# A change to a kernel

A Trainium2 kernel in raw Bass. Each change is traced through the code before it is run; then its result is given, and at the end why.

## The inputs

From the reference program:

~~~python
D_MODEL = 1024
BATCH = 1
SEQ = 512
DEPTH = 1
DEC_BATCH = 8
DEC_SEQ = 8
PAST_LEN = 2048
PAGE_SIZE = 128
N_HEADS = 8
HEAD_DIM = 128
HD_ATT = N_HEADS * HEAD_DIM
ATT_SCALE = HEAD_DIM ** -0.5
N_IDX_HEADS = 8
IDX_DIM = 64
IDX_SCALE = IDX_DIM ** -0.5 * N_IDX_HEADS ** -0.5
TOPK_MAX = 256
Q_BLOCK = 32
N_BUCKETS = 32
MAX_DISTANCE = 128
CHUNK = 128
SG_GROUPS = 8
SG_GROUP_DIM = 128
D_SG = SG_GROUPS * SG_GROUP_DIM
D_FF = 2816
CONV_W = 3
EPS = 1e-6
IN_SPLIT_SIZES = (HD_ATT, HD_ATT, HD_ATT, N_IDX_HEADS * IDX_DIM, N_IDX_HEADS, IDX_DIM, D_SG, D_SG, D_MODEL, D_MODEL)
W_IN_COLS = sum(IN_SPLIT_SIZES)
kernel_name = 'hybrid_dsa_gmlp_convffn_step'
_drawn_inputs = setup_inputs
def setup_inputs(seed: int = 0) -> dict:
    key = jax.random.key(seed)
    ks = jax.random.split(key, 24)
    f32 = jnp.float32
    n_pages = PAST_LEN // PAGE_SIZE
    n_used = DEC_BATCH * n_pages
    n_phys = n_used + n_used // 4
    def nrm(k, shape, scale=1.0):
        return jax.random.normal(k, shape, f32) * scale
    page_table = jax.random.permutation(ks[6], n_phys)[:n_used].reshape(DEC_BATCH, n_pages).astype(jnp.int32)
    return {
        'x_prompt': nrm(ks[0], (BATCH, SEQ, D_MODEL)),
        'x_sample': nrm(ks[1], (DEC_BATCH, DEC_SEQ, D_MODEL)),
        'cache_k': nrm(ks[2], (DEPTH, n_phys, PAGE_SIZE, N_HEADS, HEAD_DIM)),
        'cache_v': nrm(ks[3], (DEPTH, n_phys, PAGE_SIZE, N_HEADS, HEAD_DIM)),
        'cache_idx_k': nrm(ks[4], (DEPTH, n_phys, PAGE_SIZE, IDX_DIM)),
        'state_ffn_conv': nrm(ks[5], (DEPTH, DEC_BATCH, CONV_W - 1, 2 * D_FF)),
        'page_table': page_table,
        'rel_bias': nrm(ks[7], (N_BUCKETS, N_HEADS), 0.5),
        'norm_mix_g': 1.0 + nrm(ks[8], (DEPTH, D_MODEL), 0.05),
        'w_in': nrm(ks[9], (DEPTH, D_MODEL, W_IN_COLS), D_MODEL ** -0.5),
        'sg_norm_g': 1.0 + nrm(ks[10], (DEPTH, D_SG), 0.05),
        'sg_w_s': nrm(ks[11], (DEPTH, SG_GROUPS, CHUNK, CHUNK), CHUNK ** -0.5),
        'sg_b': 1.0 + nrm(ks[12], (DEPTH, SG_GROUPS, CHUNK), 0.05),
        'w_branch_a': nrm(ks[13], (DEPTH, HD_ATT, D_MODEL), HD_ATT ** -0.5),
        'w_branch_b': nrm(ks[14], (DEPTH, D_SG, D_MODEL), D_SG ** -0.5),
        'w_out': nrm(ks[15], (DEPTH, D_MODEL, D_MODEL), D_MODEL ** -0.5),
        'norm_ffn_g': 1.0 + nrm(ks[16], (DEPTH, D_MODEL), 0.05),
        'w_up': nrm(ks[17], (DEPTH, D_MODEL, 2 * D_FF), D_MODEL ** -0.5),
        'ffn_conv_w': nrm(ks[18], (DEPTH, CONV_W, 2 * D_FF), CONV_W ** -0.5),
        'ffn_conv_b': nrm(ks[19], (DEPTH, 2 * D_FF), 0.01),
        'w_down': nrm(ks[20], (DEPTH, D_FF, D_MODEL), D_FF ** -0.5),
        'norm_final_g': 1.0 + nrm(ks[21], (D_MODEL,), 0.05),
    }
def setup_inputs(seed=0):
    import zlib
    import numpy as np
    out = dict(_drawn_inputs(seed))
    spreads = {}
    factors = {'sg_b': 3.138, 'ffn_conv_b': 8.0}
    for name, (base, spread) in spreads.items():
        noise = np.random.default_rng([zlib.crc32(name.encode()), seed]).standard_normal(out[name].shape)
        drawn = base * np.exp(spread * noise) if base else spread * noise
        out[name] = jnp.asarray(drawn.astype(out[name].dtype))
    for name, factor in factors.items():
        out[name] = (out[name] * factor).astype(out[name].dtype)
    return out
~~~

## The kernel

This version passes the check below. Parts that the changes do not touch are left out, as marked.

~~~python
import math
from contextlib import ExitStack
import numpy as np
import concourse.bass as bass
from concourse import mybir
F32 = mybir.dt.float32
F32R = mybir.dt.float32r
I32 = mybir.dt.int32
ALU = mybir.AluOpType
ACT = mybir.ActivationFunctionType
AX_X = mybir.AxisListType.X
P = 128
D = 1024
KT = D // P
TP = 512
NB_, NS = 8, 8
# ... lines 17 to 19 left out
R = 5
H, HD = 8, 128
IDX = 64
PAGE, NPAGES = 128, 16
# ... lines 24 to 31 left out
EPS = 1e-6
# ... lines 33 to 37 left out
BIASW = 384
# ... lines 39 to 89 left out
def hybrid_kernel(nc, x_prompt, x_sample, cache_k, cache_v, cache_idx_k, state_ffn_conv, page_table, rel_bias,
# ... lines 91 to 103 left out
        def add(self, *name):
            self.slots[name] = (self.fills, self.fills % self.banks, self.fills // self.banks)
            self.fills += 1
    class Pairs:
        def __init__(self):
            self.uses, self.at, self.slots = [0, 0], 0, {}
        def add(self, *name, at=None):
            at = self.at if at is None else at
            self.slots[name] = (at, self.uses[at])
# ... lines 113 to 118 stand in the diff
            + [('gb', c) for c in range(4, 8)] + [('su', c) for c in range(6)] + rows(2, 3)
            + [('su', c) for c in range(6, 8)])
    side_at, todo = {}, list(side)
    def steps(tile):
        return KT if tile[0] == 'sv' else 2 * KT
# ... lines 124 to 135 left out
    for place in places:
        n = quota(place)
        whole = place[:3] if place[0] == 'K' else place
        side_at.setdefault(whole, [])
        part_at[place] = []
        while n and todo:
            m = min(n, steps(todo[0]) - step)
            part_at[place].append((todo[0], step, step + m))
            n, step = n - m, step + m
            if step == steps(todo[0]):
# ... lines 146 to 161 stand in the diff
    for r in range(1, 4):
        for h in range(H):
            single.add('ps', r, h)
# ... lines 165 to 267 left out
    with ctx:
        def at(name, off, words, dt=F32, rows=P):
            return nc.alloc_sbuf_tensor_at(name, [rows, words], dt, offset=ARENA + 4 * off)
        def blocks(a, n):
            return a.rearrange("p (n c) -> p n c", n=n)
        BLK = KT * T
# ... lines 274 to 288 left out
        ST = at("ST", o_st, 120)
        VT = at("VT", o_vt, 200)
        ones = at("ones", o_ones, P)
        PTAB = at("PTAB", o_ptab, NB_ * NPAGES, I32, 1)
# ... lines 293 to 298 left out
        R2 = at("R2", o_r2, 4608)
# ... lines 300 to 317 left out
        xn1 = Act("xn1", o_xh, o_xl)
        xn2 = Act("xn2", o_xl, o_x)
# ... lines 320 to 324 left out
        xT0 = blocks(at("xT0", o_x, BLK)[:, :], KT)
        xT1 = blocks(at("xT1", o_xh, BLK)[:, :], KT)
        xT2 = blocks(at("xT2", o_xl, BLK)[:, :], KT)
        SQ = [blocks(at(f"SQ{i}", o, BLK)[:, :], KT) for i, o in enumerate((o_xh, o_r1, o_x))]
# ... lines 329 to 347 left out
        def const(name, rows=P):
            o, w = COFF[name]
            return CST[0:rows, o:o + w]
        ident = const('ident')
        XL = blocks(R1[:, 0:5120], 5)
        BV = blocks(R1[:, 5120:8192], H)
        RBB = blocks(R1[0:32, 8192:9216], H)
        VR = blocks(R1[:, 9216:9472], 2)
# ... lines 356 to 361 stand in the diff
        IQSW = blocks(R3[:, 1792:2048], 4)
        IKN = [R3[:, 2048 + 512 * i:2560 + 512 * i].rearrange("p (j a d) -> p j a d", j=4, a=2) for i in range(4)]
        IKT = [R3[:, 4096 + 512 * i:4608 + 512 * i] for i in range(2)]
# ... lines 365 to 367 left out
        IKNEW = blocks(ST[:, 0:32], 4)
        RLN = ST[:, 32:64]
        TMP32 = blocks(ST[:, 64:96], 4)
# ... lines 371 to 413 left out
        YO = blocks(R1[:, 0:1024 * R], R)
        MX = [ST[:, 24 + 16 * i:28 + 16 * i] for i in range(2)]
        NM = [ST[:, 28 + 16 * i:32 + 16 * i] for i in range(2)]
# ... lines 417 to 422 stand in the diff
        def S_(name):
            if name not in sems:
                sems[name] = ctx.enter_context(nc.semaphore(name))
            return sems[name]
# ... lines 427 to 435 left out
        def bank(*n):
            return PS[:, 4 + single.slots[n][1], :]
        def pbank(*n):
            return PS[:, 2 * pair.slots[n][0]:2 * pair.slots[n][0] + 2, :]
# ... lines 440 to 443 left out
        def filled(e, *n):
            if n in single.slots:
                e.wait_ge(single_filled, single.slots[n][0] + 1)
            else:
                at, use = pair.slots[n]
                e.wait_ge(pair_filled[at], use + 1)
        def drained(e, *n):
            if n in single.slots:
                e.wait_ge(single_drained[single.slots[n][1]], single.slots[n][2] + 1)
            else:
                at, use = pair.slots[n]
                e.wait_ge(pair_drained[at], use + 1)
        def claim(e, *n):
            if n in single.slots:
                _, k, use = single.slots[n]
                if use:
                    e.wait_ge(single_drained[k], use)
            else:
                k, use = pair.slots[n]
                if use:
                    e.wait_ge(pair_drained[k], use)
        def drains(*n):
            return single_drained[single.slots[n][1]] if n in single.slots else pair_drained[pair.slots[n][0]]
        def width(r):
            return P if r < 4 else TS
# ... lines 469 to 492 left out
        def chunk_words(name):
            return {'ikw': 72 * KT, 'dn': 11 * P}.get(name[0], 256 * KT)
# ... lines 495 to 501 stand in the diff
            n, c = chunks[name][0], chunk_words(name)
            e.wait_ge(S_("high_ready"), n + 1)
            e.tensor_tensor(WL[n % NW][:, 0:c], W[n % NW][:, 0:c], WH[n % NH][:, 0:c].bitcast(F32),
                            ALU.subtract).then_inc(low_count[name][0], 1)
        def down_splits(c):
            return (4 + c,) if c < 2 else (2 * c + 2, 2 * c + 3) if c < 7 else ()
        def split_after(split):
            first, seen = {}, set()
            for n, (name, tile) in enumerate(chunk_list):
# ... lines 511 to 522 left out
            def after(*tile):
                for n in first.get(tile, ()):
                    if n + 1 < len(chunk_list):
                        split(*chunk_list[n + 1][0])
# ... lines 527 to 540 left out
        def load_keys(e, G, n):
            key_freed(e, G, n)
            kp, a = n // 2, n % 2
            e.indirect_dma_start(out=KH[(n + 2) % 4], out_offset=None,
                                 in_=cache_k[0].rearrange("n (k r) h d -> (n k) (r h d)", r=2),
                                 in_offset=bass.IndirectOffsetOnAxis(ap=KROW[:, 16 * G + kp:16 * G + kp + 1], axis=0),
                                 element_offset=2 * D * a).then_inc(key_in[n % 4], 16)
        @block.sync
        def _(sp):
            w_in_v = w_in[0].rearrange("(k p) n -> p k n", p=P)
            def load_chunk(name):
                n = chunks[name][0]
                slot = n % NW
                if n >= NW:
                    chunk_used(sp, n - NW)
                kind, i = name[0], (name[1] if len(name) > 1 else 0)
                dst = blocks(W[slot][:, :], KT)
                if kind in ('iq', 'q', 'k', 'v', 'sv', 'su', 'gb', 'ga'):
                    c = COL[kind] + 256 * i
                    sp.dma_start(dst, w_in_v[:, :, c:c + 256]).then_inc(weights_in[slot], 16)
                elif kind == 'ikw':
                    d = W[slot][:, 0:576].rearrange("p (k c) -> p k c", k=KT)
                    sp.dma_start(d[:, :, 0:64], w_in_v[:, :, COL['ik']:COL['ik'] + 64]).then_inc(weights_in[slot], 16)
                    sp.dma_start(d[:, :, 64:72], w_in_v[:, :, COL['iw']:COL['iw'] + 8]).then_inc(weights_in[slot], 16)
                elif kind in ('wb', 'wa', 'out'):
                    m = {'wb': w_branch_b, 'wa': w_branch_a, 'out': w_out}[kind]
                    sp.dma_start(dst, m[0].rearrange("(k p) n -> p k n", p=P)[:, :, 256 * i:256 * i + 256])\
                        .then_inc(weights_in[slot], 16)
                elif kind == 'up':
                    u = w_up[0].rearrange("(k p) n -> p k n", p=P)
                    for a in range(2):
                        sp.dma_start(dst[:, :, 128 * a:128 * a + 128], u[:, :, FF * a + P * i:FF * a + P * i + P])\
                            .then_inc(weights_in[slot], 16)
                else:
                    c, kh = name[1:]
                    u = w_down[0].rearrange("(k p) n -> p k n", p=P)
                    sp.dma_start(blocks(W[slot][:, 0:1408], 11), u[:, 11 * kh:11 * kh + 11, P * c:P * c + P])\
                        .then_inc(weights_in[slot], 16)
            sp.dma_start(CST[:, 0:NKEPT], consts[:, 0:NKEPT]).then_inc(S_("ident_in"), 16)
# ... lines 580 to 595 stand in the diff
                             bass.AP(page_table.tensor, NPAGES * bb, [[0, 32], [4 * NPAGES, 2], [1, NPAGES]]))\
                    .then_inc(S_("rows_in"), 16)
            sp.wait_ge(S_("table_in"), 16)
            for s in range(16):
                if s >= 4:
                    for name in {4: [('q', 0), ('q', 1), ('q', 2)], 8: [('q', 3)], 12: [('k', 0)]}.get(s, ()):
                        load_chunk(name)
                    filled(sp, 't', s - 4)
                idx_pages(sp, s, 0)
                if s == 7:
# ... lines 606 to 608 left out
                    sp.dma_start(x_scr[0], xT0).then_inc(S_("x_out"), 16)
# ... lines 610 to 684 left out
            for r in range(R):
# ... lines 686 to 688 left out
                sp.dma_start(dst, YO[0:width(r), r, :]).then_inc(S_("y_stored"), 16)
            sp.wait_ge(S_("stored_sp"), 48)
            sp.wait_ge(S_("y_stored"), 16 * R)
        @block.gpsimd
        def _(pool):
            steps = [0]
            def link(ins):
                steps[0] += 1
                ins.then_inc(S_("pool_step"), 1)
                pool.wait_ge(S_("pool_step"), steps[0])
            link(pool.memset(IKPAD[64:128, 0, :], 0.0))
            link(pool.memset(IKPAD[0:64, 1, :], 0.0))
            link(pool.memset(IQB[:, :, :], 0.0))
            pool.memset(ones[:, :], 1.0).then_inc(S_("ones_set"), 1)
            pool.wait_ge(S_("ones_set"), 1)
# ... lines 704 to 709 stand in the diff
                idx_pages(pool, s, 1)
            pool.wait_ge(S_("rows_in"), 64)
            pool.wait_ge(S_("consts_in"), 16)
            link(pool.tensor_copy(RB[:, 32:64], PROW[:, :]))
            link(pool.tensor_scalar(RB[:, 32:64], RB[:, 32:64], 64.0, const('lane')[:, 0:1], ALU.mult, ALU.add))
            link(pool.tensor_copy(KROW[:, :], RB[:, 32:64]))
            drained(pool, 'bias', H - 1)
            link(pool.memset(Vn[64:128, :], 0.0))
            pool.dma_start(bias_scr, BV).then_inc(S_("bias_out"), 16)
            pool.wait_ge(S_("bias_out"), 16)
            pool.dma_start(BT, bass.AP(bias_scr.tensor, 127, [[H * BIASW - 1, P], [BIASW, H], [1, 256]]))\
                .then_inc(S_("bt_in"), 16)
            for g in range(2):
                for j in range(4):
                    for b in range(4):
                        pool.dma_start(NBr[32 * j + 8 * b:32 * j + 8 * b + 8, g, :],
                                       bass.AP(bias_scr.tensor, 127 + (4 * g + j) * BIASW,
                                               [[H * BIASW - 1, 8], [1, 136]])).then_inc(S_("nbr_in"), 16)
            drained(pool, 'ikw')
# ... lines 729 to 736 left out
            pool.memset(ST[:, 110:111], 0.0).then_inc(S_("iqb_ready"), 1)
# ... lines 738 to 748 left out
            for r in range(R):
# ... lines 750 to 753 left out
                pool.dma_start(dst, KO[r % 2][0:width(r), :]).then_inc(S_(f"k_stored{r % 2}"), 16)
# ... lines 755 to 790 left out
            pool.memset(ST[0:1, 110:111], 0.0).then_inc(S_("new_keys_ready"), 1)
# ... lines 792 to 813 left out
            for g in range(8):
                drained(pool, 'sgs', g)
                pool.tensor_tensor(obT[:, g, :], obT[:, g, :], TMPS[g % 2], ALU.mult).then_inc(S_("ob_whole"), 1)
            for c in range(8):
                drained(pool, 'wb', c)
                pool.tensor_tensor(mT[:, c, :], mT[:, c, :], TMPS[c % 2], ALU.add)\
                    .then_inc(S_("merged"), 1)
            def squares_sum(i):
                for k in range(1, 7):
                    pool.wait_ge(S_("squares_act"), (0, 4, 12)[i] + k + 1)
                    pool.tensor_tensor(SQ[i][:, 0, :], SQ[i][:, 0, :], SQ[i][:, k, :], ALU.add)\
                        .then_inc(S_("squares_summed"), 1)
                    pool.wait_ge(S_("squares_summed"), 6 * i - 6 + k)
            squares_sum(1)
            filled(pool, 'rms', 1, 1)
            pool.wait_ge(S_("stored_pool"), 48)
# ... lines 830 to 854 left out
        def _(pe):
            def done(ins, *n):
                ins.then_inc(single_filled if n in single.slots else pair_filled[pair.slots[n][0]], 1)
            def split(name, width, nk=KT):
                n = chunks[name][0]
                pe.wait_ge(*low_count[name])
                return (blocks(WH[n % NH][:, 0:nk * width], nk), blocks(WL[n % NW][:, 0:nk * width], nk))
            def products(out, wts, cols, x, k, n, tokens, first, last):
                hi, lo = wts
# ... lines 864 to 873 stand in the diff
                        last = products(ptile(*name)[0:m, a, :], wts, cols, x, k, k,
                                        slice(HALF * a, HALF * a + HALF), k == 0, k == KT - 1)
                done(last, *name)
            def column(c):
                return slice(P * (c % 2), P * (c % 2) + P)
            def rms_sum(i, k):
                if i and k == 0:
                    pe.wait_ge(S_("squares_summed"), 6 * i)
                elif i or k < 4:
                    pe.wait_ge(S_("squares_act"), (0, 4, 12)[i] + k + 1)
                else:
                    pe.wait_ge(S_("squares_dve"), k - 3)
                for a in range(2):
                    if k == 0:
                        claim(pe, 'rms', i, a)
                    last = pe.matmul(bank('rms', i, a)[:, 0:HALF], ones[:, :], SQ[i][:, k, HALF * a:HALF * a + HALF],
                                     start=(k == 0), stop=(k == KT - 1))
                    if k == KT - 1:
                        done(last, 'rms', i, a)
            def row_tile(kind, c, r, first=0, last=KT):
                hi, lo = split((kind, c), 256)
                if first == 0:
                    claim(pe, kind, c, r)
                out, t = pbank(kind, c, r)[0:width(r), 0, 0:256], slice(P * r, P * r + width(r))
# ... lines 898 to 903 left out
            def column_tile(kind, c, first=0, last=2 * KT):
                wts = split((kind, c // 2), 256)
                if first == 0:
                    claim(pe, kind, c)
                for n in range(first, last):
                    a, k = n // KT, n % KT
                    end = products(ptile(kind, c)[:, a, :], wts, column(c), xn1, k, k,
                                   slice(HALF * a, HALF * a + HALF), k == 0, k == KT - 1)
                if last == 2 * KT:
                    done(end, kind, c)
# ... lines 914 to 922 stand in the diff
                    for i in range(4):
# ... lines 924 to 945 stand in the diff
            for m in range(4):
                last = pe.matmul(bank('iqsw')[:, 64 * m:64 * m + 64], const('swap'), iqT[:, m, TP:T],
                                 start=True, stop=True)
            done(last, 'iqsw')
            drained(pe, 'ikw')
            for i, (a, b) in enumerate(((0, TP), (TP, T))):
                claim(pe, f'ikd{i}')
                done(pe.matmul(bank(f'ikd{i}')[:, 0:b - a], const('dup', 72), IKW[0:72, a:b], start=True, stop=True),
# ... lines 954 to 1145 left out
            for c in range(8):
                project3(('out', c), split(('out', c // 2), 256), column(c), mg,
                         (lambda k: pe.wait_ge(S_("mg_split"), k + 1)) if c == 0 else None)
                if c == 0:
                    pe.wait_ge(S_("state_in"), 32)
                    for q in range(2):
                        claim(pe, 'state', q)
                        for i in range(4 if q == 0 else 2):
                            n = 64 if (q, i) == (1, 1) else P
                            last = pe.transpose(bank('state', q)[:, P * i:P * i + n], SRAW[0:n, 4 * q + i, :],
                                                ident[0:n, 0:n])
                        done(last, 'state', q)
            rms_sum(1, 0)
            rms_sum(1, 7)
            for f in range(FB):
                wts = split(('up', f), 256)
                for k2 in range(2):
                    project3(('up', f, k2), wts, column(k2), xn2,
                             (lambda k: pe.wait_ge(S_("xn_ready"), 8 + k + 1)) if (f, k2) == (0, 0) else None)
            def down(c, kh):
                hi, lo = split(('dn', c, kh), P, 11)
                if kh == 0:
                    claim(pe, 'dn', c)
                for a in range(2):
                    out, t = ptile('dn', c)[:, a, :], slice(HALF * a, HALF * a + HALF)
                    for k in range(11):
# ... lines 1172 to 1174 left out
                        pe.matmul(out, hi[:, k, :], gated(n, 0)[:, t], start=(n == 0), stop=False)
# ... lines 1176 to 1181 left out
            for c, kh in DOWN:
                down(c, kh)
                if (c, kh) == (1, 1):
                    pe.wait_ge(S_("conv_rows"), FB)
                    for q in range(2):
                        claim(pe, 'ho', q)
                        for i in range(4 if q == 0 else 3):
                            n = 4 * q + i
                            src = HCP if n == 0 else HCS[:, P * (n - 1):min(P * n, 704)]
                            m = src.shape[-1]
                            last = pe.transpose(bank('ho', q)[0:m, P * i:P * i + P], src, ident)
                        done(last, 'ho', q)
            rms_sum(2, 0)
            rms_sum(2, 7)
            for q in range(2):
                pe.wait_ge(S_("xn_whole"), 20 + 4 * q)
                for r in range(R):
                    claim(pe, 'y', r, q)
                    for i in range(4):
                        last = pe.transpose(bank('y', r, q)[0:width(r), P * i:P * i + P],
                                            YN[:, 4 * q + i, P * r:P * r + width(r)], ident)
                    done(last, 'y', r, q)
        @block.scalar
        def _(act):
            def split_high(*name):
                n, value = chunks[name]
                act.wait_ge(weights_in[n % NW], value)
                if n >= NH:
                    chunk_used(act, n - NH)
                c = chunk_words(name)
                act.activation(WH[n % NH][:, 0:c], W[n % NW][:, 0:c], ACT.Copy).then_inc(S_("high_ready"), 1)
            def square(i, kind, c):
                if kind:
                    drained(act, kind, c)
                act.activation(SQ[i][:, c, :], xT[i][:, c, :], ACT.Square).then_inc(S_("squares_act"), 1)
            def root(i):
                drained(act, 'rms', i, 0)
                drained(act, 'rms', i, 1)
                act.activation(RS[i], RS[i], ACT.Sqrt).then_inc(S_("rms_root"), 1)
            def high(x, k, ready, value, signal):
                act.wait_ge(S_(ready), value)
                act.activation(x.hi_block(k), x.whole_block(k), ACT.Copy).then_inc(S_(signal), 1)
            after = split_after(split_high)
            def side_tile(*tile):
# ... lines 1226 to 1237 left out
                act.activation(dst, src, {'sv': ACT.Copy, 'su': ACT.Gelu_apprx_tanh}.get(kind, ACT.Sigmoid))\
# ... lines 1239 to 1242 left out
                for tile in side_at.get(place, ()):
                    side_tile(*tile)
            def query(c):
# ... lines 1246 to 1269 stand in the diff
            k = 0
            for r in range(1, 4):
                for h in range(H):
# ... lines 1273 to 1278 left out
            for s in range(18):
                if s < 16:
# ... lines 1281 to 1283 left out
                    act.activation(IKT[s % 2], bank('t', s), ACT.Copy).then_inc(drains('t', s), 1)
# ... lines 1285 to 1297 left out
            act.wait_ge(S_("bias_out"), 16)
            for c in range(8):
                after('k', c)
                filled(act, 'k', c)
                act.activation(halves(kT[:, c, :]), ptile('k', c), ACT.Copy).then_inc(drains('k', c), 1)
            for r in range(R):
                for q in range(2):
# ... lines 1305 to 1307 left out
                    act.activation(KO[r % 2][0:width(r), 512 * q:512 * q + 512], bank('kt', r, q)[0:width(r)],
                                   ACT.Copy).then_inc(drains('kt', r, q), 1)
            def prompt_exp(h):
                act.wait_ge(S_("max_ready"), h + 1)
                for r in range(4):
                    n, o = P * (r + 1), SP_OFF[r]
                    last = act.activation(L[h % 2][:, o:o + n], L[h % 2][:, o:o + n], ACT.Exp,
                                          bias=NM[h % 2][:, r:r + 1], accum_out=SU[h % 2][:, r:r + 1])
                last.then_inc(S_("exp_done"), 1)
            for c in range(4):
# ... lines 1318 to 1325 left out
                for r in range(R):
# ... lines 1327 to 1330 left out
                    act.activation(dst, pbank('v', c, r)[0:width(r), 0, 0:256], ACT.Copy).then_inc(drains('v', c, r), 1)
            for h in range(H + 1):
                if h:
# ... lines 1334 to 1336 left out
                    act.activation(oaT[:, h - 1, 0:TP], bank('pv', h - 1), ACT.Copy).then_inc(drains('pv', h - 1), 1)
                if h < H:
# ... lines 1339 to 1341 left out
                    for r in range(4):
                        filled(act, 'pt', h, r)
                        act.activation(PT[:, 0:r + 1, P * r:P * r + P], blocks(bank('pt', h, r), 4)[:, 0:r + 1, :],
                                       ACT.Copy).then_inc(drains('pt', h, r), 1)
# ... lines 1346 to 1363 left out
            for G in range(2):
# ... lines 1365 to 1367 left out
                for g in range(2):
                    act.activation(LS[:, g, :], LS[:, g, :], ACT.Exp, bias=NM[0][:, g:g + 1],
                                   accum_out=SU[0][:, g:g + 1]).then_inc(S_("sample_exp"), 1)
# ... lines 1371 to 1387 left out
            for g in range(8):
                act.activation(oa.hi_block(g), oa.whole_block(g), ACT.Copy).then_inc(S_("oa_high"), 1)
# ... lines 1390 to 1398 left out
            act.activation(SS, SS, ACT.Sqrt).then_inc(S_("sv_root"), 1)
            after('wa', 6)
            filled(act, 'wa', 7)
            for g in range(8):
                high(ob, g, "ob_whole", g + 1, "ob_high")
            for c in range(8):
                after('wb', c)
                high(mg, c, "merged", c + 1, "mg_high")
            for c in range(8):
                after('out', c)
                square(1, 'out', c)
            root(1)
            for k in range(KT):
                high(xn2, k, "xn_whole", 8 + k + 1, "xn_high")
            def gated_high(f):
                act.wait_ge(S_("act_whole"), f + 1)
                act.activation(gated(f, 0), gated_whole(f), ACT.Copy).then_inc(S_("act_high"), 1)
            for f in range(FB):
                for k in range(2):
                    after('up', f, k)
# ... lines 1419 to 1422 left out
                    hp, pt = HPb[f % 2][k], pbank('up', f, k)
# ... lines 1424 to 1433 left out
                    act.activation(CB[f % 2][k], hp[:, 2:594], ACT.Identity, bias=VT[:, 156 + fb:157 + fb],
                                   scale=VT[:, 112 + fb:113 + fb]).then_inc(S_("tap2_done"), 1)
# ... lines 1436 to 1451 left out
        def _(dve):
            steps = [0]
            def link(ins):
                steps[0] += 1
                ins.then_inc(S_("dve_step"), 1)
                dve.wait_ge(S_("dve_step"), steps[0])
            def low(x, k, ready, value, signal):
                dve.wait_ge(S_(ready), value)
# ... lines 1460 to 1469 stand in the diff
                    dve.tensor_scalar(halves(RS[i])[:, a, :], bank('rms', i, a)[:, 0:HALF], 1.0 / D, EPS,
                                      ALU.mult, ALU.add).then_inc(drains('rms', i, a), 1)
                dve.wait_ge(S_("rms_root"), i + 1)
                link(dve.reciprocal(RS[i], RS[i]))
                def whole(k):
                    dst = YN if i == 2 else (xn1, xn2)[i].whole
                    dve.scalar_tensor_tensor(dst[:, k, :], xT[i][:, k, :], VT[:, gcol + k:gcol + k + 1], RS[i],
                                             ALU.mult, ALU.mult).then_inc(S_("xn_whole"), 1)
                for k in range(KT):
                    whole(k)
                    if i < 2 and k:
# ... lines 1481 to 1500 stand in the diff
            filled(dve, 'iqsw')
            dve.tensor_copy(IQSW, blocks(bank('iqsw')[:, 0:256], 4)).then_inc(drains('iqsw'), 1)
# ... lines 1503 to 1517 left out
            dve.tensor_tensor(TMP32, blocks(bank('iwrep')[:, 0:32], 4),
                              const('hmask')[:, None, :].broadcast_to([P, 4, 8]), ALU.mult).then_inc(drains('iwrep'), 1)
# ... lines 1520 to 1533 left out
            for r in range(1, 4):
                n, o = P * (r + 1), SP_OFF[r]
                for h in range(H):
# ... lines 1537 to 1540 left out
                    else:
                        dve.wait_ge(S_("relu_used"), k)
                        dve.scalar_tensor_tensor(MS[:, o:o + n], RL[k % 2][:, 0:n], IWS[:, r, h:h + 1],
                                                 MS[:, o:o + n], ALU.mult, ALU.add).then_inc(S_("relu_used"), 1)
# ... lines 1545 to 1550 left out
            for kc in range(4):
                filled(dve, 'ss', kc)
                rows, o = slice(TS * (kc // 2), TS * (kc // 2) + TS), 512 * (kc % 2)
                dve.tensor_copy(S[rows, o:o + 512], pbank('ss', kc)[rows, 0, :]).then_inc(drains('ss', kc), 1)
# ... lines 1555 to 1572 left out
            def sample_mask():
# ... lines 1574 to 1589 left out
                dve.tensor_tensor(MASK[TS:P, 1024:1024 + TS].rearrange("p (b t) -> p b t", b=8),
                                  const('newblock')[TS:P, :].rearrange("p (b t) -> p b t", b=8),
                                  M8[:, None, :].broadcast_to([TS, 8, 8]), ALU.add).then_inc(S_("sample_mask"), 1)
            def prompt_max(h):
                for r in range(4):
# ... lines 1595 to 1597 left out
                    dve.tensor_tensor_reduce(out=L[h % 2][:, o:o + n], in0=bank('pl', h, r)[:, 0:n], in1=MB[:, o:o + n],
                                             scale=1.0, scalar=MARK, op0=ALU.add, op1=ALU.max,
                                             accum_out=MX[h % 2][:, r:r + 1]).then_inc(drains('pl', h, r), 1)
                drained(dve, 'pl', h, 3)
                dve.tensor_scalar(NM[h % 2], MX[h % 2], -1.0, None, ALU.mult).then_inc(S_("max_ready"), 1)
# ... lines 1603 to 1619 left out
            for G in range(2):
# ... lines 1621 to 1671 left out
                dve.tensor_scalar(NM[0][:, 0:2], MX[0][:, 0:2], -1.0, None, ALU.mult).then_inc(S_("sample_max"), 1)
# ... lines 1673 to 1694 left out
            for c in range(8):
# ... lines 1696 to 1705 left out
                if c == 5:
                    dve.tensor_scalar(SS, SS, 1.0 / D, EPS, ALU.mult, ALU.add).then_inc(S_("sv_mean"), 1)
# ... lines 1708 to 1720 left out
            dve.tensor_tensor(BD.rearrange("p g (b t) -> p g b t", b=8),
# ... lines 1722 to 1724 left out
                              .broadcast_to([TS, 8, 8, 8]), ALU.mult).then_inc(drains('bd'), 1)
            drained(dve, 'bd')
            dve.memset(ST[0:1, 111:112], 0.0).then_inc(S_("bd_ready"), 1)
            for g in range(8):
# ... lines 1729 to 1731 left out
                dve.tensor_tensor(blocks(TMPS[g % 2][:, 0:TP], 4), blocks(bank('sg', g), 4),
                                  SB[:, g, None, :].broadcast_to([P, 4, P]), ALU.add).then_inc(drains('sg', g), 1)
                filled(dve, 'sgs', g)
                dve.tensor_tensor(blocks(TMPS[g % 2][:, TP:T], 8), blocks(bank('sgs', g)[:, 0:TS], 8),
                                  SB[:, g, None, 0:8].broadcast_to([P, 8, 8]), ALU.add).then_inc(drains('sgs', g), 1)
# ... lines 1737 to 1771 left out
            for f in range(FB):
# ... lines 1773 to 1786 left out
                dve.tensor_tensor(blocks(a[:, TP:T], 8), window(cg), window(cv), ALU.mult).then_inc(S_("act_whole"), 1)
# ... lines 1788 to 1840 left out
~~~

## The check

Each version is built for the chip and then run in the instruction-level simulator with its race detector on. The run must end, and the outputs must be finite and agree with the reference within bounds. A version can fail by a data race, a semaphore race, a deadlock, NaN or inf, wrong values, a read of memory that it has not written, or a refusal by the build. The simulator fills memory that was never written with NaN and refuses most reads of bytes that still belong to an earlier tile.

## Change 1, to the kernel above

~~~diff
--- before.py
+++ after.py
@@ -113,6 +113,7 @@
             self.uses[at] += 1
             self.at = 1 - at
     single, pair = Singles(4), Pairs()
+    RAW_AT = ((), (0, 1), (2, 3), (4,))
     def rows(*cs):
         return [('sv', c, r) for c in cs for r in range(R)]
     side = ([('ga', c) for c in range(8)] + [('gb', c) for c in range(4)] + rows(0, 1)
@@ -146,16 +147,19 @@
                 side_at[whole].append(todo.pop(0))
                 step = 0
     assert not todo
+    single.add('vec')
     for r in range(R):
-        for q in range(2):
-            single.add('x', r, q)
-    single.add('vec')
-    for a in range(2):
-        single.add('rms', 0, a)
-    for h in range(H):
+        pair.add('xs', r)
+    for h in range(4):
         single.add('bias', h)
     for m in range(4):
         pair.add('iq', m)
+        if m == 0:
+            for h in range(4, H):
+                single.add('bias', h)
+        for r in RAW_AT[m]:
+            single.add('x', r, 0)
+            single.add('x', r, 1)
     pair.add('ikw')
     for n in ('iqsw', 'ikd0', 'ikd1', 'ikwT', 'iwrep'):
         single.add(n)
@@ -356,6 +360,8 @@
         RBT = R1[0:32, 9472:9480]
         iqT = blocks(R2[:, 0:2304], 4)
         IKW = R2[:, 2304:2880]
+        SQX = R2[:, 0:1024]
+        DG = [R2[:, 1024 + P * i:1024 + P * i + P] for i in range(2)]
         IKPAD = blocks(R2[:, 2880:3904], 2)
         MS = R3[:, 0:SP_COLS]
         IQB = blocks(R3[:, 1280:1792], 4)
@@ -417,6 +423,7 @@
         SU = [ST[:, 32 + 16 * i:36 + 16 * i] for i in range(2)]
         RC = [ST[:, 36 + 16 * i:40 + 16 * i] for i in range(2)]
         SS = ST[:, 60:65]
+        SX = ST[:, 112:117]
         PEAKS = blocks(ST[:, 112:118], 2)
         PS = ctx.enter_context(nc.psum_tensor("PS", [P, 8, 512], F32))
         sems = {}
@@ -495,7 +502,7 @@
         POOL_SPLITS = ('k', 'v')
         low_count, counts = {}, [0, 0]
         for name, _ in chunk_list:
-            on_pool = name[0] in POOL_SPLITS
+            on_pool = name[0] in POOL_SPLITS or name == ('iq', 0)
             counts[on_pool] += 1
             low_count[name] = (S_("low_ready_pool" if on_pool else "low_ready"), counts[on_pool])
         def split_low(e, *name):
@@ -580,16 +587,9 @@
             for r in range(R):
                 src = x_prompt[0, P * r:P * r + P, :] if r < 4 else x_sample.rearrange("b s d -> (b s) d")
                 sp.dma_start(XL[0:width(r), r, :], src).then_inc(S_(f"x_in{r}"), 16)
+            load_chunk(('iq', 0))
             sp.dma_start(CST[:, NKEPT:NCONST], consts[:, NKEPT:NCONST]).then_inc(S_("consts_in"), 16)
-            for i, g in enumerate((norm_mix_g[0], norm_ffn_g[0], norm_final_g)):
-                sp.dma_start(VR[8 * i:8 * i + 8, 0, :], g.rearrange("(k c) -> k c", k=8)).then_inc(S_("vec_in"), 16)
-            cw = ffn_conv_w[0].rearrange("j (f c) -> (j f) c", c=P)
-            sp.dma_start(VR[24:128, 0, :], cw[0:104, :]).then_inc(S_("vec_in"), 16)
-            sp.dma_start(VR[0:28, 1, :], cw[104:132, :]).then_inc(S_("vec_in"), 16)
-            sp.dma_start(VR[28:72, 1, :], ffn_conv_b[0].rearrange("(f c) -> f c", c=P)).then_inc(S_("vec_in"), 16)
-            sp.dma_start(RBT, rel_bias).then_inc(S_("rb_in"), 16)
-            sp.dma_start(PTAB[:, :], page_table.rearrange("(o b) n -> o (b n)", o=1)).then_inc(S_("table_in"), 16)
-            for name in (('iq', 0), ('iq', 1), ('ikw',)):
+            for name in (('iq', 1), ('ikw',)):
                 load_chunk(name)
             for bb in range(4):
                 sp.dma_start(PROW[32 * bb:32 * bb + 32, :].rearrange("p (g k) -> p g k", g=2),
@@ -704,6 +704,7 @@
             pool.wait_ge(S_("rb_in"), 16)
             pool.tensor_copy(RBB, RBT[:, :, None].broadcast_to([32, H, P])).then_inc(S_("rbb_set"), 1)
             pool.wait_ge(S_("rbb_set"), 1)
+            split_low(pool, 'iq', 0)
             pool.wait_ge(S_("x_in4"), 16)
             pool.wait_ge(S_("table_in"), 16)
             for s in range(4):
@@ -864,10 +865,12 @@
                 pe.matmul(out, hi[:, k, cols], x.hi_block(n)[:, tokens], start=first, stop=False)
                 pe.matmul(out, hi[:, k, cols], x.lo_block(n)[:, tokens], start=False, stop=False)
                 return pe.matmul(out, lo[:, k, cols], x.hi_block(n)[:, tokens], start=False, stop=last)
-            def project3(name, wts, cols, x, ready=None):
+            def project3(name, wts, cols, x, ready=None, between=None):
                 claim(pe, *name)
                 m = cols.stop - cols.start
                 for a in range(2):
+                    if between and a == 1:
+                        between()
                     for k in range(KT):
                         if ready and a == 0:
                             ready(k)
@@ -914,9 +917,7 @@
             def side_parts(*place):
                 for tile, first, last in part_at[place]:
                     (row_tile if tile[0] == 'sv' else column_tile)(*tile, first, last)
-            pe.wait_ge(S_("ident_in"), 16)
-            for r in range(R):
-                pe.wait_ge(S_(f"x_in{r}"), 16)
+            def turned_rows(r):
                 for q in range(2):
                     claim(pe, 'x', r, q)
                     w = width(r)
@@ -924,22 +925,36 @@
                         last = pe.transpose(bank('x', r, q)[:, P * i:P * i + w],
                                             XL[0:w, r, P * (4 * q + i):P * (4 * q + i) + P], ident[0:w, 0:w])
                     done(last, 'x', r, q)
+            def bias_rows(hs):
+                for h in hs:
+                    claim(pe, 'bias', h)
+                    done(pe.matmul(bank('bias', h)[:, 0:BIASW], RBB[:, h, :], const('bucket', 32), start=True, stop=True),
+                         'bias', h)
+            pe.wait_ge(S_("ident_in"), 16)
             pe.wait_ge(S_("vec_in"), 96)
             claim(pe, 'vec')
             pe.transpose(bank('vec')[:, 0:128], VR[:, 0, :], ident)
             done(pe.transpose(bank('vec')[:, 128:200], VR[0:72, 1, :], ident[0:72, 0:72]), 'vec')
-            pe.wait_ge(S_("ones_set"), 1)
-            for k in range(KT):
-                rms_sum(0, k)
+            for r in range(R):
+                w = width(r)
+                pe.wait_ge(S_("row_scale"), r + 1)
+                claim(pe, 'xs', r)
+                for k in range(KT):
+                    last = pe.matmul(pbank('xs', r)[:, k // 4, P * (k % 4):P * (k % 4) + w],
+                                     XL[0:w, r, P * k:P * k + P], DG[r % 2][0:w, 0:w], start=True, stop=True)
+                done(last, 'xs', r)
             pe.wait_ge(S_("rbb_set"), 1)
             pe.wait_ge(S_("consts_in"), 16)
-            for h in range(H):
-                claim(pe, 'bias', h)
-                done(pe.matmul(bank('bias', h)[:, 0:BIASW], RBB[:, h, :], const('bucket', 32), start=True, stop=True),
-                     'bias', h)
+            bias_rows(range(4))
             for m in range(4):
-                project3(('iq', m), split(('iq', m // 2), 256), column(m), xn1,
-                         (lambda k: pe.wait_ge(S_("xn_ready"), k + 1)) if m == 0 else None)
+                if m == 0:
+                    project3(('iq', m), split(('iq', m // 2), 256), column(m), xn1,
+                             lambda k: pe.wait_ge(S_("xn_ready"), 3), lambda: pe.wait_ge(S_("xn_ready"), R))
+                    bias_rows(range(4, H))
+                else:
+                    project3(('iq', m), split(('iq', m // 2), 256), column(m), xn1)
+                for r in RAW_AT[m]:
+                    turned_rows(r)
             project3(('ikw',), split(('ikw',), 72), slice(0, 72), xn1)
             drained(pe, 'iq', 3)
             claim(pe, 'iqsw')
@@ -1246,24 +1261,48 @@
                 after('q', c)
                 filled(act, 'q', c)
                 act.activation(halves(qT[:, c, :]), ptile('q', c), ACT.Copy, scale=ATT_SCALE).then_inc(drains('q', c), 1)
+            for i, g in enumerate((norm_mix_g[0], norm_ffn_g[0], norm_final_g)):
+                act.dma_start(VR[8 * i:8 * i + 8, 0, :], g.rearrange("(k c) -> k c", k=8)).then_inc(S_("vec_in"), 16)
+            cw = ffn_conv_w[0].rearrange("j (f c) -> (j f) c", c=P)
+            act.dma_start(VR[24:128, 0, :], cw[0:104, :]).then_inc(S_("vec_in"), 16)
+            act.dma_start(VR[0:28, 1, :], cw[104:132, :]).then_inc(S_("vec_in"), 16)
+            act.dma_start(VR[28:72, 1, :], ffn_conv_b[0].rearrange("(f c) -> f c", c=P)).then_inc(S_("vec_in"), 16)
+            act.dma_start(RBT, rel_bias).then_inc(S_("rb_in"), 16)
+            act.dma_start(PTAB[:, :], page_table.rearrange("(o b) n -> o (b n)", o=1)).then_inc(S_("table_in"), 16)
+            act.wait_ge(S_("ones_set"), 1)
+            act.activation(ST[:, 118:119], ones[:, 0:1], ACT.Sqrt)
+            def row_sum(r):
+                w = width(r)
+                act.wait_ge(S_(f"x_in{r}"), 16)
+                act.activation(SQX[0:w], XL[0:w, r, :], ACT.Square, accum_out=SX[0:w, r:r + 1]).then_inc(S_("row_sum"), 1)
+                act.wait_ge(S_("row_mean"), r + 1)
+                act.activation(SX[0:w, r:r + 1], SX[0:w, r:r + 1], ACT.Sqrt).then_inc(S_("row_root"), 1)
+            def row_high(r):
+                t = slice(P * r, P * r + width(r))
+                drained(act, 'xs', r)
+                act.activation(xn1.hi[:, :, t], xn1.whole[:, :, t], ACT.Copy).then_inc(S_("xn_high"), 1)
+            def bias_out(hs):
+                for h in hs:
+                    filled(act, 'bias', h)
+                    act.activation(BV[:, h, :], bank('bias', h)[:, 0:BIASW], ACT.Copy).then_inc(drains('bias', h), 1)
             for r in range(R):
-                filled(act, 'x', r, 0)
-                act.activation(xT0[:, 0:4, P * r:P * r + width(r)], blocks(bank('x', r, 0), 4)[:, :, 0:width(r)],
-                               ACT.Copy).then_inc(drains('x', r, 0), 1)
-            drained(act, 'x', R - 1, 0)
-            for k in range(4):
-                square(0, None, k)
-            split_high('iq', 0)
-            root(0)
-            for h in range(H):
-                filled(act, 'bias', h)
-                act.activation(BV[:, h, :], bank('bias', h)[:, 0:BIASW], ACT.Copy).then_inc(drains('bias', h), 1)
-            for k in range(KT):
-                high(xn1, k, "xn_whole", k + 1, "xn_high")
+                row_sum(r)
+                if r:
+                    row_high(r - 1)
+                if r == 3:
+                    split_high('iq', 0)
+            row_high(R - 1)
+            bias_out(range(4))
             for m in range(4):
                 after('iq', m)
                 filled(act, 'iq', m)
                 act.activation(halves(iqT[:, m, :]), ptile('iq', m), ACT.Copy).then_inc(drains('iq', m), 1)
+                if m == 0:
+                    bias_out(range(4, H))
+                for r in RAW_AT[m]:
+                    filled(act, 'x', r, 0)
+                    act.activation(xT0[:, 0:4, P * r:P * r + width(r)], blocks(bank('x', r, 0), 4)[:, :, 0:width(r)],
+                                   ACT.Copy).then_inc(drains('x', r, 0), 1)
             after('ikw')
             filled(act, 'ikw')
             act.activation(halves(IKW[0:72, :]), ptile('ikw')[0:72], ACT.Copy).then_inc(drains('ikw'), 1)
@@ -1460,10 +1499,6 @@
                 dve.tensor_tensor(x.lo_block(k), x.whole_block(k), x.hi_block(k).bitcast(F32), ALU.subtract)\
                     .then_inc(S_(signal), 1)
             after = split_after(lambda *name: split_low(dve, *name) if name[0] not in POOL_SPLITS else None)
-            def squares_low():
-                for k in range(4, 8):
-                    dve.tensor_tensor(SQ[0][:, k, :], xT0[:, k, :], xT0[:, k, :], ALU.mult)\
-                        .then_inc(S_("squares_dve"), 1)
             def normalise(i, gcol):
                 for a in range(2):
                     filled(dve, 'rms', i, a)
@@ -1481,20 +1516,50 @@
                         low((xn1, xn2)[i], k - 1, "xn_high", 8 * i + k, "xn_ready")
                 if i < 2:
                     low((xn1, xn2)[i], KT - 1, "xn_high", 8 * i + KT, "xn_ready")
-            for r in range(R):
-                filled(dve, 'x', r, 1)
-                dve.tensor_copy(xT0[:, 4:8, P * r:P * r + width(r)], blocks(bank('x', r, 1), 4)[:, :, 0:width(r)])\
-                    .then_inc(drains('x', r, 1), 1)
-            drained(dve, 'x', R - 1, 1)
-            squares_low()
+            def row_scale(r):
+                w = width(r)
+                dve.wait_ge(S_("row_sum"), r + 1)
+                dve.tensor_scalar(SX[0:w, r:r + 1], SX[0:w, r:r + 1], 1.0 / D, EPS, ALU.mult, ALU.add)\
+                    .then_inc(S_("row_mean"), 1)
+                dve.wait_ge(S_("row_root"), r + 1)
+                link(dve.reciprocal(SX[0:w, r:r + 1], SX[0:w, r:r + 1]))
+                if r >= 2:
+                    filled(dve, 'xs', r - 2)
+                dve.tensor_scalar(DG[r % 2][0:w, 0:w], ident[0:w, 0:w], SX[0:w, r:r + 1], None, ALU.mult)\
+                    .then_inc(S_("row_scale"), 1)
+            def row_whole(r):
+                w = width(r)
+                filled(dve, 'xs', r)
+                dve.tensor_tensor(xn1.whole[:, :, P * r:P * r + w],
+                                  pbank('xs', r).rearrange("p a (b c) -> p (a b) c", c=P)[:, :, 0:w],
+                                  VT[:, 0:KT, None].broadcast_to([P, KT, w]), ALU.mult)\
+                    .then_inc(drains('xs', r), 1)
+            def row_low(r):
+                t = slice(P * r, P * r + width(r))
+                dve.wait_ge(S_("xn_high"), r + 1)
+                dve.tensor_tensor(xn1.lo[:, :, t], xn1.whole[:, :, t], xn1.hi[:, :, t].bitcast(F32), ALU.subtract)\
+                    .then_inc(S_("xn_ready"), 1)
+            dve.wait_ge(S_("ident_in"), 16)
             filled(dve, 'vec')
             dve.tensor_copy(VT[:, :], bank('vec')[:, 0:200]).then_inc(drains('vec'), 1)
             drained(dve, 'vec')
-            drained(dve, 'x', R - 1, 0)
-            split_low(dve, 'iq', 0)
-            normalise(0, 0)
-            for t in (('iq', 0), ('iq', 2)):
-                after(*t)
+            for r in range(R):
+                row_scale(r)
+                if r:
+                    row_whole(r - 1)
+                if r > 1:
+                    row_low(r - 2)
+            row_whole(R - 1)
+            row_low(R - 2)
+            row_low(R - 1)
+            after('iq', 0)
+            for m in (1, 2, 3):
+                if m == 2:
+                    after('iq', 2)
+                for r in RAW_AT[m]:
+                    filled(dve, 'x', r, 1)
+                    dve.tensor_copy(xT0[:, 4:8, P * r:P * r + width(r)], blocks(bank('x', r, 1), 4)[:, :, 0:width(r)])\
+                        .then_inc(drains('x', r, 1), 1)
             dve.wait_ge(S_("ident_in"), 16)
             dve.wait_ge(S_("consts_in"), 16)
             dve.tensor_copy(MS[:, 0:P], const('caus'))
~~~

### Trace

**Step 1. The hunks in order.**
- `RAW_AT` maps m to x rows: none, (0,1), (2,3), (4).
- Slot plan: singles run vec, bias 0-3, bias 4-7, x rows. Five `xs` pairs come before `iq`. `rms,0` is dropped.
- `SQX` = R2[0:1024] and `DG` = R2[1024:1280], both inside iqT. `SX` = ST[112:117].
- `('iq',0)` now counts on `low_ready_pool`.
- SP: `('iq',0)` loads earlier. The VR, RBT and PTAB loads leave this queue.
- Pool: `split_low(pool,'iq',0)`.
- PE: `between` in `project3`; `turned_rows`, `bias_rows`, `xs` matmuls. The x transposes move and the `rms_sum(0,k)` loop goes.
- ACT: VR, RBT and PTAB DMAs, `row_sum`, `row_high`, `bias_out`. `square(0,...)`, `root(0)` and `high(xn1,...)` go.
- DVE: `row_scale`, `row_whole`, `row_low`. `squares_low` and `normalise(0, 0)` go.

**Step 2. Slots.** Singles: vec is fill 0, bias 0-3 are 1-4, bias 4-7 are 5-8, x rows 0-1 are 9-12, rows 2-3 are 13-16, row 4 is 17-18, and iqsw is 19. PE fills vec, `bias_rows(range(4))`, `bias_rows(range(4, H))` after iq 0, then `turned_rows` after iq 1, 2 and 3. That matches, so `single_filled` thresholds name the right tile. If both indices start at 0, xs 0-4 take pairs 0,1,0,1,0 and iq 0-3 take 1,0,1,0, with ikw on 1. Each claim waits for the previous use's drain, so DVE and ACT increments on one `pair_drained` are ordered.

**Step 3. Could the row pipeline lock?** ACT does row_sum(0), row_sum(1), row_high(0), row_sum(2), row_high(1), and so on. DVE does row_scale(0), row_scale(1), row_whole(0), row_scale(2), row_whole(1), row_low(0). row_sum(0) increments `row_sum` to 1; DVE raises `row_mean` to 1; ACT raises `row_root` to 1; DVE writes DG[0] and `row_scale` is 1; PE fills xs 0. row_high(0) needs xs 0 drained, done by row_whole(0) after row_scale(1), whose ACT half precedes row_high(0). Middle: row_scale(2) waits `filled(dve, 'xs', 0)` before rewriting DG[0], already met. Last: row_scale(4) needs row_sum(4), after row_high(2) and row_high(3); the latter in fact follows row_sum(4), in the same trip. row_high(2), in trip 3, needs row_whole(2), which DVE issues in its trip 3. `split_high('iq', 0)` at r = 3 needs only the weights. No cycle here.

**Step 4. Operands and memory in the new front.** SQX is rewritten by row_sum(r+1) only after `row_mean` r+1, which DVE raises after row_sum(r) completed. iqT overwrites SQX and DG only after iq 0 is filled, and PE issued that after xs 4; the Trainium skill states that matmuls complete in program order. `xs` writes eight column blocks in two banks, each `start=True, stop=True`. The skill says such a start clears bits and not data, so nothing accumulated is lost. ST has 120 words, so columns 112-118 fit. `ident` is waited for by DVE, and VT by `drained(dve, 'vec')`.

**Step 5. iq 0's early start.** The first half is 288 tokens if HALF is T/2; rows 0-2 cover 384, and `xn_ready` ≥ 3 covers them. The second half waits for R = 5. `xn_ready` comes from `row_low`, five increments. The low weights come from Pool, which signals `low_ready_pool` 1 for `('iq',0)`. `vec_in` still totals six DMAs, 96. These hold. The definitions of `xn1.hi` and `xn1.lo` are in left-out lines and are not judged.

**Step 6. What did the removed blocks feed?** Removed increments: `squares_act` four from `square(0, None, k)`; `squares_dve` four; `rms_root` one from `root(0)`; `xn_whole` eight and `xn_ready` eight from the old normalise(0), and `xn_high` eight from `high(xn1, ...)`. The replacements give `xn_high` five, `xn_ready` five, and nothing to `xn_whole`, `rms_root` or `squares_act`. Are the later absolute thresholds lowered? The diff does not touch them:
- `pool.wait_ge(S_("squares_act"), (0, 4, 12)[i] + k + 1)`, for i = 1
- `dve.wait_ge(S_("rms_root"), i + 1)`
- `high(xn2, k, "xn_whole", 8 + k + 1, "xn_high")`
- `low((xn1, xn2)[i], k - 1, "xn_high", 8 * i + k, "xn_ready")`
- PE's wait on `xn_ready` for `8 + k + 1`

**Step 7. Running squares_sum(1).** ACT runs `square(1, 'out', c)` for c = 0..7, so `squares_act` now ends at 8 (before: 4 + 8 = 12, agreeing with the printed offset 12 for i = 2). Pool waits 4 + k + 1: k = 1 waits 6, k = 2 waits 7, k = 3 waits 8, all met. k = 4 waits 9, which is not met. `squares_summed` stays at 3.

**Step 8. Can anything raise it later?** ACT's next step is `root(1)`, which waits for `drained(act, 'rms', 1, 0)`. DVE drains that in normalise(1) after `filled(dve, 'rms', 1, a)`. PE fills it in `rms_sum(1, 7)`, behind `rms_sum(1, 0)`, which waits `squares_summed` ≥ 6. Pool holds that at 3. The i = 2 squares belong after root(1) and the xn2 work on ACT's in-order stream. The old offsets 0, 4, 12 leave no room for an unseen increment. Pool, PE, DVE and ACT therefore wait in a ring.

**Step 9. The second shortage.** Even past that ring, root(1) would bring `rms_root` to 1 while normalise(1) waits for 2, and `xn_whole` would reach 8 where ACT's first xn2 wait needs 9. The missing counts only make waits harder, so they open no early pass and no new race.

**Step 10. Weighing.** The front half traces cleanly on its printed lines. The certain fault is the second norm's thresholds, still counting increments that the removed first norm supplied; it is met on every schedule at `squares_sum(1)`, k = 4. The forecast is a deadlock, unless a left-out line trips something earlier.

Verdict before the run: it deadlocks (chance of passing: 3 in 100).

### Result

The version deadlocked.

~~~text
DeadlockException: Deadlock detected!
simulate(): machine quiescent with 18 timeline(s) still parked — deadlock:
  core 0 I-13907: parked on SemWait { wait: SyncWait { sync_type: semaphore, id: 193, ant_name: Some("squares_summed"), wait_mode: sem_ge_imm, wait_value: Some(6), wait_reg: None }, receive_overhead_ns: 12 }
  core 0 I-18252: parked on SemWait { wait: SyncWait { sync_type: semaphore, id: 105, ant_name: Some("single_drained2"), wait_mode: sem_ge_imm, wait_value: Some(66), wait_reg: None }, receive_overhead_ns: 4 }
  core 0 I-20238: parked on SemWait { wait: SyncWait { sync_type: semaphore, id: 100, ant_name: Some("single_filled"), wait_mode: sem_ge_imm, wait_value: Some(263), wait_reg: None }, receive_overhead_ns: 7 }
[cut]
~~~

## Trying a fix

Steps 7 to 9 found this fault. The parked `squares_summed` wait for 6 is PE's in `rms_sum(1, 0)`, and the message is cut. Consumer offsets must match the new counts, through `20 + 4 * q` for `YN`.

~~~diff
--- before.py
+++ after.py
@@ -822,5 +822,5 @@
             def squares_sum(i):
                 for k in range(1, 7):
-                    pool.wait_ge(S_("squares_act"), (0, 4, 12)[i] + k + 1)
+                    pool.wait_ge(S_("squares_act"), (0, 0, 8)[i] + k + 1)
                     pool.tensor_tensor(SQ[i][:, 0, :], SQ[i][:, 0, :], SQ[i][:, k, :], ALU.add)\
                         .then_inc(S_("squares_summed"), 1)
@@ -884,5 +884,5 @@
                     pe.wait_ge(S_("squares_summed"), 6 * i)
                 elif i or k < 4:
-                    pe.wait_ge(S_("squares_act"), (0, 4, 12)[i] + k + 1)
+                    pe.wait_ge(S_("squares_act"), (0, 0, 8)[i] + k + 1)
                 else:
                     pe.wait_ge(S_("squares_dve"), k - 3)
@@ -1177,5 +1177,5 @@
                 for k2 in range(2):
                     project3(('up', f, k2), wts, column(k2), xn2,
-                             (lambda k: pe.wait_ge(S_("xn_ready"), 8 + k + 1)) if (f, k2) == (0, 0) else None)
+                             (lambda k: pe.wait_ge(S_("xn_ready"), R + k + 1)) if (f, k2) == (0, 0) else None)
             def down(c, kh):
                 hi, lo = split(('dn', c, kh), P, 11)
@@ -1210,5 +1210,5 @@
             rms_sum(2, 7)
             for q in range(2):
-                pe.wait_ge(S_("xn_whole"), 20 + 4 * q)
+                pe.wait_ge(S_("xn_whole"), 12 + 4 * q)
                 for r in range(R):
                     claim(pe, 'y', r, q)
@@ -1449,5 +1449,5 @@
             root(1)
             for k in range(KT):
-                high(xn2, k, "xn_whole", 8 + k + 1, "xn_high")
+                high(xn2, k, "xn_whole", k + 1, "xn_high")
             def gated_high(f):
                 act.wait_ge(S_("act_whole"), f + 1)
@@ -1505,5 +1505,5 @@
                     dve.tensor_scalar(halves(RS[i])[:, a, :], bank('rms', i, a)[:, 0:HALF], 1.0 / D, EPS,
                                       ALU.mult, ALU.add).then_inc(drains('rms', i, a), 1)
-                dve.wait_ge(S_("rms_root"), i + 1)
+                dve.wait_ge(S_("rms_root"), i)
                 link(dve.reciprocal(RS[i], RS[i]))
                 def whole(k):
@@ -1514,7 +1514,7 @@
                     whole(k)
                     if i < 2 and k:
-                        low((xn1, xn2)[i], k - 1, "xn_high", 8 * i + k, "xn_ready")
+                        low((xn1, xn2)[i], k - 1, "xn_high", R + k, "xn_ready")
                 if i < 2:
-                    low((xn1, xn2)[i], KT - 1, "xn_high", 8 * i + KT, "xn_ready")
+                    low((xn1, xn2)[i], KT - 1, "xn_high", R + KT, "xn_ready")
             def row_scale(r):
                 w = width(r)
~~~

Norm 1 now starts from zero in `squares_act`, `rms_root` and `xn_whole`, and from R = 5 in `xn_high` and `xn_ready`. Norm 2 starts from 8 squares and 8 whole blocks. Each consumer again waits for its own block, so the ring opens without an early pass. A left-out line may still hold an old total, and the deadlock may have hidden a race or a later fault, but the printed producers and consumers agree. Chance of passing: 82 in 100.

The patched version passed the check.

The run confirms that the check passes with the lowered offsets and with `R + k`; no hunk was run alone, and the patched version was not run on a chip. The patch cures the fault: each consumer again waits for the increment of its own block. It gives up neither the row pipeline nor any overlap. The printed lines show no further place to mend; the branches for i = 0 in `rms_sum` and `normalise` are only left unused.

## Why change 1 failed

A wait for at least a count names an event only while the total before it is what its constant assumes. The rule comes from the code's counting. Before change 1 the first norm's own increments made up those totals: 4 on `squares_act`, 1 on `rms_root`, and 8 each on `xn_whole`, `xn_high` and `xn_ready`. A chip would hang too: the Trainium skill's page on debugging hangs lists unsatisfiable semaphore waits as a cause (not run).

The trace in hindsight. Steps 6 to 8 decided it. Step 9 is false in "`xn_whole` would reach 8": even past its `rms_root` wait, DVE issues `whole(0)` and `whole(1)`, then `low` waits for `xn_high` 9, which has 5, so `xn_whole` stops at 2. Its `rms_root` shortage, 1 against 2, is right; the patched version has neither shortage. Step 8 rests on left-out lines for where the i = 2 squares and the `normalise(1)` call stand. The result supports step 3: the run got past the front pipeline.

To carry over. When a change alters how often an early stage increments semaphores shared with a later stage, or removes that stage, recount every absolute threshold the later stage waits for. If replacement work increments the same semaphores by another amount, count that in or give it its own names.
